# A change to a kernel

A Trainium2 kernel in raw Bass. Each change is traced through the code before it is run; then its result is given, and at the end why.

## The inputs

From the reference program:

~~~python
D_MODEL = 1024
BATCH = 1
SEQ = 256
DEPTH = 1
GLA_HEADS = 4
GLA_DK = 64
GLA_DV = 128
GLA_GATE_RANK = 16
GLA_GATE_TEMP = 16.0
GLA_CHUNK = 64
SWA_HEADS = 8
SWA_KV_HEADS = 2
SWA_HEAD_DIM = 64
SWA_WINDOW = 128
SWA_BLOCK = 128
PEER_HEADS = 8
PEER_N_KEYS = 128
PEER_N_EXPERTS = PEER_N_KEYS * PEER_N_KEYS
PEER_QUERY_DIM = 256
PEER_TOPK = 16
PEER_TOKEN_BLOCK = 128
RMS_EPS = 1e-6
GLA_QK_WIDTH = GLA_HEADS * GLA_DK
GLA_WIDTH = GLA_HEADS * GLA_DV
SWA_WIDTH = SWA_HEADS * SWA_HEAD_DIM
SWA_KV_WIDTH = SWA_KV_HEADS * SWA_HEAD_DIM
MIX_WIDTH = GLA_WIDTH + SWA_WIDTH
IN_WIDTH = 2 * GLA_QK_WIDTH + GLA_WIDTH + GLA_GATE_RANK + GLA_WIDTH + SWA_WIDTH + 2 * SWA_KV_WIDTH
DEPTH_2 = 2
N_HEADS = 8
HEAD_DIM = D_MODEL // N_HEADS
Q_LORA = 256
KV_LORA = 128
IDX_HEADS = 8
IDX_DIM = 64
IDX_TOPK_MAX = 256
N_KV_GROUPS = 2
HEADS_PER_GROUP = N_HEADS // N_KV_GROUPS
CMP_LEN = 32
CMP_STRIDE = 16
CMP_HID = 256
SLC_BLK = 64
N_SLC_MAX = 16
WIN = 512
D_FF = 4 * D_MODEL
Q_BLK = 128
def setup_inputs(seed=0):
    out = dict(first_inputs(seed))
    for name, value in second_inputs(seed + 1).items():
        if name != "x":
            out[name + "_2"] = value
    return out
def setup_inputs(seed=0):
    import zlib
    import numpy as np
    out = dict(_drawn_inputs(seed))
    spreads = {}
    factors = {'norm2_g': 3.291,
     'b_gla_alpha': 2.944,
     'gla_norm_g': 3.818,
     'swa_norm_g': 3.269,
     'g_attn_2': 2.708,
     'g_mlp_2': 15.709,
     'a_g_q_lat_2': 3.11,
     'a_g_kv_lat_2': 8.0,
     'a_g_k_idx_2': 3.164,
     'g_kv_shared_2': 200.0,
     'cmp_pos_k_2': 28.37,
     'g_final_2': 175.449,
     'cmp_pos_v_2': 64.0}
    for name, (base, spread) in spreads.items():
        noise = np.random.default_rng([zlib.crc32(name.encode()), seed]).standard_normal(out[name].shape)
        drawn = base * np.exp(spread * noise) if base else spread * noise
        out[name] = __import__('jax').numpy.asarray(drawn.astype(out[name].dtype))
    for name, factor in factors.items():
        out[name] = (out[name] * factor).astype(out[name].dtype)
    return out
~~~

## The kernel

This version passes the check below. Parts that the changes do not touch are left out, as marked.

~~~python
from contextlib import ExitStack
import concourse.bass as bass
from concourse import mybir
ALU = mybir.AluOpType
ACT = mybir.ActivationFunctionType
F32 = mybir.dt.float32
BF16 = mybir.dt.bfloat16
F32R = mybir.dt.float32r
U32 = mybir.dt.uint32
I32 = mybir.dt.int32
AX = mybir.AxisListType.X
P = 128
T = 256
TT = T // P
D = 1024
C = D // P
# ... lines 17 to 19 left out
GH, GK, GV, CHUNK, SUB = 4, 64, 128, 64, 16
# ... lines 21 to 25 left out
PH, NKEY, TOPK = 8, 128, 16
NH, HD = 8, 128
IH, IDIM, ITOP = 8, 64, 64
QL = 256
# ... lines 30 to 37 left out
SLOT, _n = {}, 0
for _name, _k in _COUNTS:
    SLOT[_name] = _n
# ... lines 41 to 49 left out
USE, _n = {}, 0
for _name, _k in _USES:
    USE[_name] = _n
# ... lines 53 to 68 left out
BODY = 8
_COLS = [("b_ada", 48), ("n1", 8), ("n2", 8), ("b_alpha", 2), ("gla_g", 4), ("swa_g", 4), ("fin", 8),
         ("attn", 16), ("mlp", 16), ("q_lat", 2), ("kv_lat", 1), ("k_idx", 1), ("kv_sh", 8), ("fin2", 8),
# ... lines 72 to 80 left out
NORMS = ["n1", "swa", "gla", "n2", "fin", "attn0", "lat", "mlp0", "attn1", "mlp1", "fin2"]
NORM = {n: i + 1 for i, n in enumerate(NORMS)}
SQUARED = {n: i + 1 for i, n in enumerate(n for n in NORMS if n not in ("fin", "attn0", "lat", "mlp0", "attn1", "mlp1"))}
# ... lines 84 to 91 left out
        for k in ("swa", "dsa", "nsa")}
OUTNO, _outs = [], {}
for _u in UNITS:
    OUTNO.append(_outs.setdefault(_u[:3], len(_outs)))
NSA_OUT = OUTNO[SPAN["nsa"][0]]
SEMS = """c_loaded x_loaded cols_loaded relb_loaded small_loaded xn_ready h_scaled h_chunks h2_sq h2_scaled h2_hi h2_lo consts_made casts_made c_silu ada_used chain_dve chain_act chain_pool slots_used evacs alr_psum
alr_copied z_psum squares sums roots normed la_parts ex_ready ex_done silu_done gla_ops kl_psum kl_copied gla_scores
# ... lines 99 to 105 stand in the diff
cmp_t_copied weights_row_loaded rows_done row_squares row_roots out_ready out_stored""".split()
def build(nc, xT_d, c_d, cols_d, ada_d, weights_d, small_d, alpha_d, keys_d, relb_d, onehot_d, sinks_d, fin_row_d, w1k_d, out_d):
    ctx = ExitStack()
    with ctx:
        place = {"next": -(-nc.sbuf_base // 64) * 64}
        def sb(name, shape, dt=F32, offset=None):
            size = {F32: 4, F32R: 4, BF16: 2}[dt]
# ... lines 113 to 128 left out
        big = sb("big", [P, NKEY, T])
# ... lines 130 to 132 left out
        sq = sb("sq", [P, C, T])
        R = sb("R", [P, 3 * T])
        tk = sb("tk", [P, 2304])
        ones = sb("ones", [P, P])
        ident = sb("ident", [P, P])
# ... lines 138 to 142 left out
        eps = sb("eps", [P, 1])
        stats = sb("stats", [P, 16])
# ... lines 145 to 217 left out
        small = area("back", C, 32)
        cq, ckv, ki = area("back", 2, T), area("back", T), area("back", T)
        qi, qa = area("back", 4, T), area("back", NH, T)
        ckvT = area("back", TT, P)
        wi = area("back", TT, IH)
# ... lines 223 to 231 left out
        HS = area("back", C, T)
# ... lines 233 to 246 left out
        HTb = area("back", C, T)
        act_h, act_l = area_r("act_h", 4, T), area_r("act_l", 4, T)
        pacc = ctx.enter_context(nc.psum_tensor("pacc", [P, C, T], F32))
        paccf = pacc[:, :, :].rearrange("p a b -> p (a b)")
        pu = ctx.enter_context(nc.psum_tensor("pu", [P, 2, 512], F32))
        pm = ctx.enter_context(nc.psum_tensor("pm", [P, 512], F32))
        pn = ctx.enter_context(nc.psum_tensor("pn", [P, 512], F32))
        iota_ps = paccf[:, 3 * 512:3 * 512 + P]
        row_dram = nc.dram_tensor("bias_row", (NH, P, BROW), F32, kind="Internal").ap()
        def slot(n):
            return ring[:, n % RING, :]
        def column(name, i=0):
            return cols[:, COL[name] + i:COL[name] + i + 1]
        def strided(view, dims):
            a = view.ap
            return bass.AP(tensor=view.tensor, offset=view.offset, ap=[list(a[0])] + [list(d) for d in dims])
# ... lines 263 to 265 left out
        def over_columns(col):
            return bass.AP(tensor=col.tensor, offset=col.offset, ap=[list(col.ap[0]), [0, P]])
        def score_psum(u, banks=4):
            return (pm[:, 0:T], pn[:, 0:T], pu[:, 0, 0:T], pu[:, 1, 0:T])[u % banks]
# ... lines 270 to 272 left out
        for wide in (scr, tk, early_h, early_l, kp.rearrange("p a b -> p (a b)")):
            first_rows += [wide[:, k * D:(k + 1) * D] for k in range(2)]
        first_rows += [rs.rearrange("p a b -> p (a b)"), vg.rearrange("p a b c -> p (a b c)")]
        def first_part(n):
            return (n // 2, 2) if n < C else (2 + n // 4, 4)
        def mod_row(n):
            return first_rows[n] if n < 2 * C else aring[:, n % ARING, :]
        def row_bank(h):
            return paccf[:, h % 2 * 512:(h % 2 + 1) * 512]
        def entry(e):
# ... lines 283 to 292 stand in the diff
            return (pu[:, 0, :], pu[:, 1, :], pm[:, :], pn[:, :])[c // 2][:, c % 2 * T:(c % 2 + 1) * T]
        def turned_psum(u):
            at0 = (1024, 1536)[u % 2] if UNITS[u][0] == "nsa" else (512, 1536)[u % 2]
            return paccf[:, at0:at0 + T]
        def out_psum(w, rows):
            if w >= NSA_OUT:
                lane = (w - NSA_OUT) % 8
# ... lines 300 to 308 left out
        def split_high(act, name, k, g=None):
            n = SLOT[name] + k
            act.wait_ge(slot_full[n % RING], tick(g, BODY // RING * 16, 16 * (n // RING + 1)))
            act.wait_ge(s["slots_used"], tick(g, BODY, n - 1))
            for half in halves:
                nc.scalar.activation(ring_hi[:, n % 2, half], ring[:, n % RING, half], ACT.Copy).then_inc(s["split_hi"], 1)
# ... lines 315 to 322 left out
        def _(sp):
            for dst, src, sem in ((cols[:, :], cols_d, "cols_loaded"), (relb[0:NB, :], relb_d, "relb_loaded"),
# ... lines 325 to 327 left out
                sp.dma_start(dst, src).then_inc(s[sem], 16)
# ... lines 329 to 332 left out
            with sp.Fori(1, NSLOT // RING) as g:
                for k in range(RING):
                    sp.wait_ge(s["slots_used"], g * RING + (k + 1 - RING))
# ... lines 336 to 343 left out
        def _(pool):
            n = [0]
            def step(ins):
                n[0] += 1
                ins.then_inc(s["chain_pool"], 1)
                pool.wait_ge(s["chain_pool"], n[0])
# ... lines 350 to 377 left out
            pool.wait_ge(s["slots_used"], SLOT["peer_q"])
            pool.wait_ge(s["x_split"], 2 * XSPLIT["w_out"] + 2)
            pool.wait_ge(s["ada_used"], MOD)
            parts = [(k, min(k + 4, hi)) for lo, hi in ((GATED_FROM, mid_lo), (mid_hi, NKEY)) for k in range(lo, hi, 4)]
# ... lines 382 to 385 left out
            nc.gpsimd.memset(ones_flag, 1.0).then_inc(s["ones_set"], 1)
            with pool.Fori(0, NKEY // BODY) as g:
                for k in range(BODY):
                    split_low(pool, nc.gpsimd, "peer_u", k, g)
            pool.wait_ge(s["x_ready"], 2)
            pool.wait_ge(s["row_stored"], 16)
            for h in range(NH):
                src = bass.AP(tensor=row_dram.tensor, offset=h * P * BROW + P - 1, ap=[[BROW - 1, P], [1, T]])
# ... lines 394 to 399 stand in the diff
                step(nc.gpsimd.tensor_tensor(XT[:, c, :], XT[:, c, :], r_own, ALU.mult))
            for c in range(C):
                last = nc.gpsimd.tensor_scalar(XT[:, c, :], XT[:, c, :], column("fin", c), None, ALU.mult)
            last.then_inc(s["x_ready"], 1)
            step(nc.gpsimd.memset(cmask, 1.0))
            step(nc.gpsimd.memset(blk, 1.0))
            step(nc.gpsimd.affine_select(out=cmask, in_=cmask, compare_op=ALU.is_ge, fill=0.0, base=1 - CL,
# ... lines 407 to 414 left out
            def add_squares(name):
                for c in range(1, C):
                    pool.wait_ge(s["raw_sq"], RAW[name] + c + 1)
                    last = nc.gpsimd.tensor_tensor(ssum, sq[:, 0, :] if c == 1 else ssum, sq[:, c, :], ALU.add)
# ... lines 419 to 440 left out
            pool.wait_ge(s["slots_used"], SLOT["a_o"])
# ... lines 442 to 454 left out
            pool.wait_ge(s["slots_used"], SLOT["mlp1"])
            pool.dma_start(fin_row[:, :], fin_row_d.partition_broadcast(P)).then_inc(s["weights_row_loaded"], 16)
        @block.tensor
        def _(pe):
# ... lines 459 to 461 left out
            def project(n, e, rhs):
                wait_slot(n)
                if e >= 2:
                    pe.wait_ge(s["evacs"], e - 1)
# ... lines 466 to 468 left out
                last.then_inc(s["slots_used"], 1)
            def project_tokens(n, e, lhs, copied=None):
# ... lines 471 to 473 left out
                pe.wait_ge(s["evacs"], e - 1)
                for tt in range(TT):
                    for c in range(C):
                        last = mm(entry(e)[:, tt * P:(tt + 1) * P], lhs[:, c, tt * P:(tt + 1) * P],
                                  slot(n)[:, c * P:(c + 1) * P], start=(c == 0), stop=(c == C - 1))
                        if copied and c == 0 and tt == 0:
                            last.then_inc(s["slots_used"], 1)
                last.then_inc(s["slots_used"], 1)
            def norm_sum(k, chunks=C):
# ... lines 483 to 485 left out
                last.then_inc(s["sums"], 1)
# ... lines 487 to 493 left out
            def up_slot(name, k, e, g, per_round, x=None, xs=(Xh, Xl)):
                n = SLOT[name] + k
                pe.wait_ge(s["evacs"], tick(g, per_round, e - 1))
# ... lines 497 to 547 left out
            def attend(kind, query, keys, values, extra=None, between=None, later=False):
# ... lines 549 to 570 left out
                def products(u):
# ... lines 572 to 657 left out
            for h in range(GH):
                for c in range(NCHUNK):
                    for i in range(NSUB):
                        rows = slice((c % 2) * 64, (c % 2) * 64 + 64)
                        col = ((h // 2) * TT + c // 2) * CHUNK + i * SUB
# ... lines 663 to 726 left out
            for h in range(GH):
                for tt in range(TT):
                    col = 8 + h * TT + tt
                    last = mm((pm, pn)[h // 2][:, (h % 2 * TT + tt) * P:(h % 2 * TT + tt + 1) * P], over_columns(R[:, col:col + 1]),
                              ident[:, :], start=True, stop=True)
            last.then_inc(s["spreads"], 1)
# ... lines 733 to 748 left out
            h2_sums(C - 1).then_inc(s["sums"], 1)
            pe.wait_ge(s["normed"], NORM["gla"])
            pe.wait_ge(s["inverses"], 4)
            for tt in range(TT):
                last = mm(pn[:, tt * P:(tt + 1) * P], over_columns(R[:, tt:tt + 1]), ident[:, :], start=True, stop=True)
            last.then_inc(s["spreads"], 1)
            def first_query():
                n, e = SLOT["peer_q"], USE["peer_q"]
                pe.wait_ge(s["evacs"], e - 1)
# ... lines 758 to 762 left out
                last.then_inc(s["slots_used"], 1)
            def key_scores(i):
                pe.wait_ge(s["evacs"], USE["peer_q"] + i + 1)
# ... lines 766 to 782 left out
            for k in range(LISTS_AT, GATED_FROM):
                up_slot("peer_u", k, USE["peer_u"] + k, None, 0)
                if k == LISTS_AT + 2:
# ... lines 786 to 791 left out
                    last.then_inc(s["lists_psum"], 1)
            with pe.Fori(GATED_FROM // BODY, (GATED_FROM + GROUPS) // BODY) as g:
                for k in range(BODY):
                    up_slot("peer_u", k, USE["peer_u"] + k, g, BODY)
                    pe.wait_ge(s["onehots"], tick(g, BODY, k - GATED_FROM + 1))
                    pe.wait_ge(s["combined"], tick(g, BODY, k - GATED_FROM + 1))
# ... lines 798 to 801 left out
                    last.then_inc(s["products"], 1)
# ... lines 803 to 805 left out
            def open_acc():
                for b in range(2 * 4):
                    last = mm(paccf[:, b * T:(b + 1) * T], zeros[:, 0:P], zeros[:, :], start=(b % 2 == 0), stop=False,
                              skip_group_check=True)
                return last
            def close_acc():
                for b in range(2 * 4):
                    last = mm(paccf[:, b * T:(b + 1) * T], zeros[:, 0:P], zeros[:, :], start=False, stop=True,
                              skip_group_check=True)
                last.then_inc(s["acc_done"], 1)
            pe.wait_ge(s["combined"], GROUPS + 2)
            pe.wait_ge(s["weighted"], GROUPS + 2)
            open_acc()
            with pe.Fori(0, NKEY // BODY) as g:
# ... lines 820 to 824 left out
            def latent_slot(i, ready):
                n = SLOT["a_in"] + i
                wait_slot(n)
                for c in range(C):
                    if ready:
                        pe.wait_ge(s["fin_in"], c + 1)
                    last = mm(latent(i), slot(n)[:, c * P:(c + 1) * P], HTb[:, c, :], start=(c == 0), stop=(c == C - 1))
# ... lines 832 to 867 stand in the diff
                tt, h = i // IH, i % IH
                rows = slice((h % 2) * 64, (h % 2) * 64 + 64)
                if i >= 4:
                    pe.wait_ge(s["rel_relu"], i - 3)
                mm(score_psum(i)[:, 0:(tt + 1) * P], qi[rows, h // 2, tt * P:(tt + 1) * P], ki[rows, 0:(tt + 1) * P],
                   start=True, stop=True).then_inc(s["rel_psum"], 1)
            pe.wait_ge(s["q_in"], 1)
            for i in range(2):
                n = SLOT["uq"] + i
                wait_slot(n)
                for h in range(4):
                    for r in range(2):
                        last = mm(pacc[:, 4 * i + h, :], slot(n)[:, r * 512 + h * P:r * 512 + (h + 1) * P], cq[:, r, :],
                                  start=(r == 0), stop=(r == 1))
                last.then_inc(s["slots_used"], 1)
            pe.wait_ge(s["rel_relu"], TT * IH)
            pe.wait_ge(s["ckv_in"], 1)
            for tt in range(TT):
                last = nc.tensor.transpose(pn[:, tt * P:(tt + 1) * P], ckv[:, tt * P:(tt + 1) * P], ident[:, :])
# ... lines 887 to 890 left out
            for h in range(NH):
                last = mm(pacc[:, h, :], slot(n)[:, h * P:(h + 1) * P], qT[:, h, :], start=True, stop=True)
            last.then_inc(s["slots_used"], 1)
# ... lines 894 to 902 left out
            last.then_inc(s["slots_used"], 1)
# ... lines 904 to 912 left out
            def residual_rows(product):
                for c in range(C):
                    pe.wait_ge(s["evacs"], USE[product] + c + 1)
                    for tt in range(TT):
                        at0 = tt * D + c * P
                        mm(paccf[:, at0:at0 + P], XT[:, c, tt * P:(tt + 1) * P], ident[:, :], start=(c % 4 == 0), stop=False,
                           skip_group_check=True)
# ... lines 920 to 965 left out
            pe.wait_ge(s["normed"], NORM["attn1"])
# ... lines 967 to 1050 left out
        def _(act):
            n = [0]
            def step(ins):
                n[0] += 1
                ins.then_inc(s["chain_act"], 1)
                act.wait_ge(s["chain_act"], n[0])
            def f(out, in_, func, **k):
                return nc.scalar.activation(out, in_, func, **k)
# ... lines 1059 to 1063 left out
            def raw_high(name, c):
                col, at0 = raw_gain[name]
# ... lines 1066 to 1076 left out
            def attend(kind, out_of, between=None, later=False):
# ... lines 1078 to 1095 left out
                def outs(u):
                    if UNITS[u][5]:
                        rows, dst = out_of(u)
# ... lines 1099 to 1128 left out
            for c in range(C):
                act.wait_ge(s["h_scaled"], c + 1)
                f(HTf[:, c, :], HTf[:, c, :], ACT.Identity, bias=mod[:, 2 * c + 1:2 * c + 2],
                  scale=mod[:, 2 * c:2 * c + 1]).then_inc(s["h_chunks"], 1)
# ... lines 1133 to 1187 left out
            for par in range(2):
                dst = og.rearrange("p h (a b t) -> p h a b t", a=2, b=2)[:, :, :, par, :]
# ... lines 1190 to 1192 left out
            act.wait_ge(s["evacs"], USE["w_in"] + 18)
            f(rs, rs, ACT.Silu).then_inc(s["silu_done"], 1)
            act.wait_ge(s["normed"], NORM["swa"])
# ... lines 1196 to 1198 left out
            act.wait_ge(s["sums"], NORM["gla"])
            f(R[:, 8:8 + GH * TT], paccf[:, 0:GH * TT], ACT.Sqrt, scale=1.0 / GV, bias=eps[:, 0:1]).then_inc(s["roots"], 1)
# ... lines 1201 to 1205 left out
            for i in range(4, C - 1):
# ... lines 1207 to 1210 left out
                act.wait_ge(s["evacs"], USE["w_out"] + i + 1)
                for c in (2 * i - 8, 2 * i - 7):
                    f(sq[:, c, :], XT[:, c, :], ACT.Square).then_inc(s["h2_sq"], 1)
            split_high(act, "peer_q", 1)
            act.wait_ge(s["evacs"], USE["w_out"] + C)
            squares(XT[:, C - 2:C, :], sq[:, C - 2:C, :])
            act.wait_ge(s["sums"], NORM["n2"])
            f(R[:, 0:TT].rearrange("p (a b) -> p a b", b=1),
              paccf[:, 0:TT * 512].rearrange("p (a b) -> p a b", b=512)[:, :, 0:1],
              ACT.Sqrt, scale=1.0 / D, bias=eps[:, 0:1]).then_inc(s["roots"], 1)
            for c in range(C):
                act.wait_ge(s["h2_scaled"], c + 1)
                f(Xh[:, c, :], HTf[:, c, :], ACT.Identity, bias=mod[:, 24 + c:25 + c]).then_inc(s["h2_hi"], 1)
# ... lines 1224 to 1240 left out
            def expert_tile(k, g=None):
                act.wait_ge(s["slots_used"], tick(g, BODY, SLOT["peer_u"] + k + 1))
                dst = big[:, k, :] if g is None else big[:, bass.ds(g * BODY + k, 1), :]
                f(dst, entry(USE["peer_u"] + k), ACT.Gelu).then_inc(s["evacs"], 1)
            def gated_tile(k, place, g=None):
                act.wait_ge(s["slots_used"], tick(g, BODY, SLOT["peer_u"] + k + 1))
                act.wait_ge(s["weighted"], tick(g, BODY, k - GATED_FROM + 1))
                f(place, entry(USE["peer_u"] + k), ACT.Gelu).then_inc(s["evacs"], 1)
            def value_slice(k, g=None):
                src = big[:, k, :] if g is None else big[:, bass.ds(g * BODY + k, 1), :]
                f(vh[:, k % 2, :], src, ACT.Copy).then_inc(s["slice_hi"], 1)
# ... lines 1252 to 1258 left out
            f(tk[:, 1024:1280], tk[:, 1024:1280], ACT.Exp).then_inc(s["gates_exp"], 1)
            Rl = R[:, 0:768].rearrange("p (q t) -> p q t", q=3)
            for k in range(LISTS_AT, GATED_FROM):
                split_high(act, "peer_u", k + 2)
                expert_tile(k)
                if k == LISTS_AT + 3:
                    act.wait_ge(s["lists_psum"], 1)
                    for tt in range(TT):
                        last = f(Rl[:, :, tt * P:(tt + 1) * P],
                                 (pm, pn)[tt][:, 0:3 * P].rearrange("p (q t) -> p q t", q=3), ACT.Copy)
                    last.then_inc(s["lists_copied"], 1)
# ... lines 1270 to 1273 left out
            act.wait_ge(s["combined"], GROUPS + 2)
            for k in range(GATED_FROM + GROUPS, NKEY):
                if k + 2 < NKEY:
                    split_high(act, "peer_u", k + 2)
                else:
                    value_slice(k + 2 - NKEY)
                    split_high(act, "peer_v", k + 2 - NKEY)
                gated_tile(k, slab_psum(k))
            act.wait_ge(s["weighted"], NKEY - GATED_FROM + 2)
            with act.Fori(0, NKEY // BODY - 1) as g:
                for k in range(BODY):
                    split_high(act, "peer_v", k + 2, g)
                    value_slice(k + 2, g)
            for k in range(NKEY - BODY, NKEY - 2):
                split_high(act, "peer_v", k + 2)
                value_slice(k + 2)
            act.wait_ge(s["acc_done"], 1)
            f(scr[:, 0:D], paccf[:, 0:D], ACT.Copy).then_inc(s["acc_copied"], 1)
            for c in range(C):
# ... lines 1293 to 1312 stand in the diff
                if i >= 4:
                    act.wait_ge(s["rel_added"], i - 3)
                f(rel[:, i % 4, 0:(tt + 1) * P], score_psum(i)[:, 0:(tt + 1) * P], ACT.Relu).then_inc(s["rel_relu"], 1)
            for i in range(2):
                act.wait_ge(s["slots_used"], SLOT["uq"] + i + 1)
                last = f(qT[:, 4 * i:4 * i + 4, :], pacc[:, 4 * i:4 * i + 4, :], ACT.Copy)
            last.then_inc(s["q_copied"], 1)
            act.wait_ge(s["ckv_psum"], 1)
            f(ckvT, pn[:, 0:T].rearrange("p (a b) -> p a b", a=TT), ACT.Copy).then_inc(s["ckv_copied"], 1)
            act.wait_ge(s["slots_used"], SLOT["uk"] + 1)
            f(qa, pacc[:, :, :], ACT.Copy, scale=float(HD) ** -0.5).then_inc(s["qabs_copied"], 1)
# ... lines 1324 to 1327 left out
            act.wait_ge(s["slots_used"], SLOT["uv"] + 1)
            both_high(pacc)
            split_high(act, "a_o", 1)
            def after_product(product, name):
                for i in range(C):
                    act.wait_ge(s["evacs"], USE[product] + i + 1)
# ... lines 1334 to 1339 left out
            def mlp(name, x_no, tiles):
                root(NORM[name])
                def hidden_tile(k, g=None):
                    j, done = k % 4, (k // BODY) * 4 + k % 4
                    act.wait_ge(s["evacs"], tick(g, 4, USE[name] + done + 1))
# ... lines 1345 to 1367 left out
            for kv in range(2):
                act.wait_ge(s["windows_ready"], 2 * kv + 2)
                f(xk_h[:, kv, :, :], xk[:, kv, :, :], ACT.Copy).then_inc(s["xk_hi"], 1)
            act.wait_ge(s["slots_used"], SLOT["kv"] + 8)
            act.wait_ge(s["normed"], NORM["attn1"])
            both_high(HTb)
            def w1k_high(i):
# ... lines 1375 to 1377 left out
                for half in halves:
                    f(ring_hi[:, (SLOT["w1v"] + i) % 2, half], w1_raw[i][:, half], ACT.Copy).then_inc(s["split_hi"], 1)
# ... lines 1380 to 1384 left out
            def hidden(kv):
                act.wait_ge(s[("w1_used", "slots_used")[kv]], (8, SLOT["w1v"] + 8)[kv])
                f(hgelu[0:2 * NCMP, kv, :], (pm, pn)[kv][0:2 * NCMP, 0:HID], ACT.Gelu_apprx_tanh).then_inc(s["hid_gelu"], 1)
# ... lines 1388 to 1398 left out
            for i in range(C):
# ... lines 1400 to 1407 left out
                elif i == 1:
                    act.wait_ge(s["w2_psum"], 1)
                    f(kc, paccf[:, 0:2 * NCMP], ACT.Copy).then_inc(s["kc_copied"], 1)
# ... lines 1411 to 1435 left out
        def _(dve):
            v = nc.vector
            n = [0]
            def step(ins):
                n[0] += 1
                ins.then_inc(s["chain_dve"], 1)
                dve.wait_ge(s["chain_dve"], n[0])
# ... lines 1443 to 1455 left out
            def attend(kind, bias, filler=None):
# ... lines 1457 to 1469 left out
                def normed(u):
# ... lines 1471 to 1573 left out
            for par in range(2):
                dst = pm_sb.rearrange("p (a b) c d -> p a b c d", b=2)[:, :, par, :, :]
# ... lines 1576 to 1601 left out
            for par in range(2):
                src = paccf[:, 512 + par * 512:1024 + par * 512].rearrange("p (a t) -> p a t", a=2)[:, :, CHUNK:T]
                dst = ogh[:, :, par, CHUNK:T]
# ... lines 1605 to 1643 left out
            def raw_low(name, c):
                col, at0 = raw_gain[name]
# ... lines 1646 to 1652 left out
                    v.tensor_tensor(XT[:, i, :], entry(e), XT[:, i, :], ALU.add).then_inc(s["evacs"], 1)
# ... lines 1654 to 1673 left out
                        v.tensor_tensor(XT[:, i, :], entry(e), XT[:, i, :], ALU.add).then_inc(s["evacs"], 1)
# ... lines 1675 to 1678 left out
                v.tensor_copy(stats[:, 0:1], stats[:, 0:1]).then_inc(s["x_ready"], 1)
# ... lines 1680 to 1687 left out
            v.tensor_copy(stats[:, 0:1], stats[:, 0:1]).then_inc(s["x_ready"], 1)
# ... lines 1689 to 1699 left out
            v.tensor_copy(stats[:, 0:1], stats[:, 0:1]).then_inc(s["normed"], 1)
# ... lines 1701 to 1755 left out
            v.tensor_tensor(g3, g3, strided(mx[:, 0:1], [[1, 16], [0, 16]]), ALU.subtract).then_inc(s["gate_logits"], 1)
# ... lines 1757 to 1759 left out
            v.tensor_tensor(lists[:, 2, :, :].rearrange("p a (h k) -> p (a h) k", k=16), g3,
                            strided(mx[:, 0:1], [[1, 16], [0, 16]]), ALU.mult).then_inc(s["lists_ready"], 1)
            dve.wait_ge(s["lists_copied"], 1)
# ... lines 1763 to 1768 left out
            def second_keys(j, g=None):
# ... lines 1770 to 1773 left out
                last.then_inc(s["onehots"], 1)
            def combine(j, g=None):
                dve.wait_ge(s["products"], tick(g, BODY, j + 1 - (GATED_FROM if g is not None else 0)))
                w = big[:, :, j * 4:j * 4 + 4] if g is None else big[:, :, bass.ds(g * 4 * BODY + (4 * j - 4 * GATED_FROM), 4)]
                dve.wait_ge(s["weighted"], tick(g, BODY, j + 2 - (GATED_FROM if g is not None else 0)))
                v.tensor_tensor(w, (pm, pn)[j % 2][:, :].rearrange("p (t e) -> p e t", t=4), w, ALU.mult)\
                    .then_inc(s["combined"], 1)
            def weigh(k, place, g=None):
                dve.wait_ge(s["evacs"], tick(g, BODY, USE["peer_u"] + k + 1))
                w = big[:, k, :] if g is None else big[:, bass.ds(g * BODY + k, 1), :].rearrange("p a b -> p (a b)")
                v.tensor_tensor(w, place, w, ALU.mult).then_inc(s["weighted"], 1)
# ... lines 1785 to 1788 left out
            v.tensor_copy(stats[:, 0:1], stats[:, 0:1]).then_inc(s["combined"], 2)
            v.tensor_copy(stats[:, 1:2], stats[:, 1:2]).then_inc(s["weighted"], 2)
            dve.wait_ge(s["ones_set"], 1)
# ... lines 1792 to 1795 left out
            dve.wait_ge(s["evacs"], USE["peer_u"] + GATED_FROM)
            with dve.Fori(GATED_FROM // BODY, (GATED_FROM + GROUPS) // BODY - 1) as g:
                for k in range(BODY):
                    combine(k, g)
                    first_keys(k + 2, g)
                    dve.wait_ge(s["combined"], tick(g, BODY, k - GATED_FROM + 3))
                    weigh(k, slab_psum(k), g)
                    second_keys(k + 2, g)
            for j in range(GROUPS - BODY, GROUPS):
# ... lines 1805 to 1807 left out
                dve.wait_ge(s["combined"], j + 3)
# ... lines 1809 to 1811 left out
            for k in range(GATED_FROM + GROUPS, NKEY):
                if k + 2 >= NKEY:
                    slice_low(k + 2 - NKEY)
                    split_low(dve, v, "peer_v", k + 2 - NKEY)
                weigh(k, slab_psum(k))
            dve.wait_ge(s["weighted"], NKEY - GATED_FROM + 2)
            with dve.Fori(0, NKEY // BODY - 1) as g:
                for k in range(BODY):
                    split_low(dve, v, "peer_v", k + 2, g)
# ... lines 1821 to 1834 stand in the diff
                dve.wait_ge(s["fin_x"], c + 1)
                v.tensor_scalar(HTb[:, c, :], XT[:, c, :], fin_col[:, c:c + 1], None, ALU.mult).then_inc(s["fin_in"], 1)
            for c in range(C):
                dve.wait_ge(s["turned"], c // 2 + 1)
                v.scalar_tensor_tensor(XT[:, c, :], turned_acc(c), mod[:, 40 + c:41 + c], XT[:, c, :],
                                       ALU.mult, ALU.add).then_inc(s["fin_x"], 1)
                if c:
                    attn_in(c - 1)
# ... lines 1843 to 1883 stand in the diff
                L = (tt + 1) * P
                dve.wait_ge(s["rel_relu"], i + 1)
                if i % IH:
                    dve.wait_ge(s["rel_added"], i)
                    v.scalar_tensor_tensor(score[:, tt, 0:L], rel[:, i % 4, 0:L], wi[:, tt, h:h + 1], score[:, tt, 0:L],
                                           ALU.mult, ALU.add).then_inc(s["rel_added"], 1)
                else:
                    v.tensor_scalar(score[:, tt, 0:L], rel[:, i % 4, 0:L], wi[:, tt, h:h + 1], None, ALU.mult)\
# ... lines 1892 to 1904 left out
            dve.wait_ge(s["x_ready"], 2)
# ... lines 1906 to 1918 left out
            dve.wait_ge(s["x_ready"], 3)
            v.tensor_copy(stats[:, 0:1], stats[:, 0:1]).then_inc(s["normed"], 2)
# ... lines 1921 to 1923 left out
            def mlp_out(name, k):
                inverse_root(NORM[name])
                v.tensor_copy(stats[:, 0:1], stats[:, 0:1]).then_inc(s["normed"], 1)
                def relu(k, g=None):
                    j, done = k % 4, (k // BODY) * 4 + k % 4
                    dve.wait_ge(s["slots_used"], tick(g, BODY, SLOT[name] + k + 1))
                    v.scalar_tensor_tensor(relu_t[:, j, :], entry(USE[name] + j), 0.0, R[:, 0:T], ALU.max, ALU.mult)\
                        .then_inc(s["evacs"], 1)
# ... lines 1932 to 1953 left out
            dve.wait_ge(s["acc_done"], 2)
# ... lines 1955 to 1961 left out
            def window(i):
                kv, g = i // 2, i % 2
                dve.wait_ge(s["evacs"], USE["kv"] + 4)
# ... lines 1965 to 1967 left out
            def kv_out(i):
                dve.wait_ge(s["slots_used"], SLOT["kv"] + i + 1 + (i >= 8))
                if i < 8:
                    v.tensor_tensor(KV[:, KV_TILES[i], :], entry(USE["kv"] + i), R[:, 0:T], ALU.mult).then_inc(s["evacs"], 1)
                else:
                    v.tensor_copy(KV[:, KV_TILES[i], :], entry(USE["kv"] + i)).then_inc(s["evacs"], 1)
# ... lines 1974 to 2075 left out
def kernel(**inputs):
# ... lines 2077 to 2116 left out
    small = np.concatenate([alr, a_in[:, 448:456], b_in[:, D:]], axis=1).reshape(C, P, 48).transpose(1, 0, 2)
# ... lines 2118 to 2147 left out
~~~

## The check

Each version is built for the chip and then run in the instruction-level simulator with its race detector on. The run must end, and the outputs must be finite and agree with the reference within bounds. A version can fail by a data race, a semaphore race, a deadlock, NaN or inf, wrong values, a read of memory that it has not written, or a refusal by the build. The simulator fills memory that was never written with NaN and refuses most reads of bytes that still belong to an earlier tile.

## Change 1, to the kernel above

~~~diff
--- before.py
+++ after.py
@@ -99,7 +99,7 @@
 gla_scores_masked state_psum states_ready intra_psum inter_psum intra_copied inverses spreads gla_o_ready gla_done att_inverse att_prebias chosen gates_done att_scored
 att_biased att_max att_exp att_normed att_transposed att_copied att_pv att_out peer_scored peer_copied
 peer_read split_hi split_lo split_lo_pool x_hi x_split raw_hi raw_lo raw_sq sum_ready x_chunks slice_hi slice_lo act_hi gate_logits gates_exp lists_ready
-lists_psum lists_copied ones_set onehots products combined weighted acc_copied turned acc_done x_ready fin_x fin_sq fin_in hs_in lat_sq lat_scaled q_in ckv_in widx_psum
+lists_psum lists_copied ones_set onehots products combined weighted acc_copied turned acc_done x_ready fin_x fin_sq fin_in own_spread lat_sq lat_scaled q_in ckv_in widx_psum
 widx_copied rel_psum rel_relu rel_added causal_done relb_spread row_psum row_copied row_stored bias_loaded
 bias_ready q_copied qabs_copied ckv_psum ckv_copied act_tiles hs_ready windows_ready w1_full w1_used xk_hi xk_lo w2_copied w2_psum hid_gelu hid_psum
 hid_copied hid_spread kc_copied vc_ready gate_psum gate_exp cmp_psum cmp_shifted cmp_exp cmp_ready cmp_t
@@ -283,10 +283,13 @@
             return pu[:, e % 2, 0:T]
         def slab_psum(k):
             return (paccf[:, 0:T], paccf[:, 1024:1024 + T])[k % 2] if k < GATED_FROM + GROUPS else (pm, pn)[k % 2][:, 0:T]
-        fin_w = tk[:, 0:D].rearrange("p (a b) -> p a b", b=P)
         fin_col = tk[:, D:D + 2 * C]
-        r_own, r_both, r_both2 = R[:, 0:T], R[:, T:2 * T], R[:, 2 * T:3 * T]
-        lat = tk[:, D + T:D + 4 * T]
+        fin_pair = tk[:, D + 64:D + 64 + 2 * C].rearrange("p (a b) -> p a b", b=2)
+        tok = tk[:, D + 2 * C:D + 2 * C + 16]
+        t_own, t_square, t_both, t_lat, t_idx = tok[:, 0:2], tok[:, 2:4], tok[:, 4:6], tok[:, 6:12], tok[:, 12:14]
+        r_own = R[:, 0:T]
+        def lat_col(tt, q):
+            return t_lat[:, 3 * tt + q:3 * tt + q + 1]
         def latent(i):
             return paccf[:, i * 512:i * 512 + T]
         def turned_acc(c):
@@ -394,6 +397,7 @@
                 pool.dma_start(Bt[:, h, :], src).then_inc(s["bias_loaded"], 16)
             pool.dma_start(small, small_d[:, :, 16:48]).then_inc(s["bias_loaded"], 16)
             pool.wait_ge(s["normed"], NORM["fin"])
+            pool.wait_ge(s["own_spread"], 1)
             pool.wait_ge(s["fin_in"], C)
             pool.wait_ge(s["fin_sq"], C)
             for c in range(C):
@@ -832,36 +836,53 @@
                 last.then_inc(s["slots_used"], 1)
             latent_slot(0, True)
             pe.wait_ge(s["fin_x"], 4)
-            for c in range(C):
-                pe.wait_ge(s["fin_sq"], c + 1)
-                mm(pu[:, 0, 0:T], ones[:, :], sq[:, c, :], start=(c == 0), stop=(c == C - 1), skip_group_check=True)
-                last = mm(pu[:, 1, 0:T], fin_w[:, c, :], sq[:, c, :], start=(c == 0), stop=(c == C - 1), skip_group_check=True)
+            for tt in range(TT):
+                for c in range(C):
+                    pe.wait_ge(s["fin_sq"], c + 1)
+                    last = mm(pu[:, 0, 2 * tt:2 * tt + 2], sq[:, c, tt * P:(tt + 1) * P], fin_pair[:, c, :], start=(c == 0), stop=(c == C - 1))
             last.then_inc(s["sums"], 2)
-            for i in range(1, 4):
-                latent_slot(i, False)
+            def spread_tokens(dst, col):
+                for tt in range(TT):
+                    last = mm(dst[:, tt * P:(tt + 1) * P], over_columns(col(tt)), ident[:, :], start=True, stop=True)
+                return last
+            latent_slot(1, False)
             pe.wait_ge(s["fin_x"], C)
-            pe.wait_ge(s["lat_sq"], 2)
-            mm(pn[:, 0:T], ones[:, :], sq[:, 0, :], start=True, stop=False)
-            mm(pn[:, 0:T], ones[:, :], sq[:, 1, :], start=False, stop=True)
-            pe.wait_ge(s["lat_sq"], 4)
-            mm(pm[:, :], ones[:, :], sq[:, 2:4, :], start=True, stop=True).then_inc(s["sums"], 1)
+            pe.wait_ge(s["inverses"], 5)
+            spread_tokens(pm[:, 0:T], lambda tt: t_own[:, tt:tt + 1]).then_inc(s["spreads"], 1)
+            latent_slot(2, False)
+            latent_slot(3, False)
             n, e = SLOT["q_idx"], USE["q_idx"]
+            def index_query(j):
+                for r in range(2):
+                    last = mm(pu[:, (e + j // 2) % 2, j % 2 * T:(j % 2 + 1) * T], slot(n)[:, r * 512 + j * P:r * 512 + (j + 1) * P], cq[:, r, :],
+                              start=(r == 0), stop=(r == 1))
+                return last
+            def index_weight(tt):
+                for c in range(C):
+                    last = mm(pm[:, tt * 8:tt * 8 + 8], HTb[:, c, tt * P:(tt + 1) * P], small[:, c, 0:8],
+                              start=(c == 0), stop=(c == C - 1))
+                return last
             wait_slot(n)
             pe.wait_ge(s["roots"], NORM["attn0"])
             pe.wait_ge(s["evacs"], USE["a_in"] + 2)
-            for j in range(4):
-                for r in range(2):
-                    last = mm(pu[:, (e + j // 2) % 2, j % 2 * T:(j % 2 + 1) * T], slot(n)[:, r * 512 + j * P:r * 512 + (j + 1) * P], cq[:, r, :],
-                              start=(r == 0), stop=(r == 1))
-            last.then_inc(s["slots_used"], 1)
+            index_query(0)
+            index_query(1)
+            pe.wait_ge(s["lat_sq"], 4)
+            for tt in range(TT):
+                for q, i in ((0, 0), (0, 1), (1, 2), (2, 3)):
+                    last = mm(pn[:, 3 * tt + q:3 * tt + q + 1], sq[:, i, tt * P:(tt + 1) * P], ones[:, 0:1], start=(i != 1), stop=(i != 0))
+            last.then_inc(s["sums"], 1)
+            index_query(2)
+            index_query(3).then_inc(s["slots_used"], 1)
             pe.wait_ge(s["bias_loaded"], 16 * (NH + 1))
-            pe.wait_ge(s["hs_in"], 1)
-            pe.wait_ge(s["lat_scaled"], 1)
-            for tt in range(TT):
-                for c in range(C):
-                    last = mm(pm[:, tt * 8:tt * 8 + 8], HS[:, c, tt * P:(tt + 1) * P], small[:, c, 0:8],
-                              start=(c == 0), stop=(c == C - 1))
-            last.then_inc(s["widx_psum"], 1)
+            pe.wait_ge(s["own_spread"], 1)
+            index_weight(0)
+            pe.wait_ge(s["inverses"], 6)
+            spread_tokens(pn[:, 0:T], lambda tt: lat_col(tt, 2))
+            spread_tokens(pn[:, T:2 * T], lambda tt: lat_col(tt, 0))
+            spread_tokens(paccf[:, 1024 + T:1024 + 2 * T], lambda tt: lat_col(tt, 1)).then_inc(s["spreads"], 1)
+            index_weight(1).then_inc(s["widx_psum"], 1)
+            pe.wait_ge(s["lat_scaled"], 2)
             pe.wait_ge(s["evacs"], e + 2)
             pe.wait_ge(s["widx_copied"], 1)
             for i in range(TT * IH):
@@ -1293,20 +1314,30 @@
                 act.wait_ge(s["fin_x"], c + 1)
                 f(sq[:, c, :], XT[:, c, :], ACT.Square).then_inc(s["fin_sq"], 1)
             act.wait_ge(s["sums"], NORM["attn0"])
-            f(r_own, pu[:, 0, 0:T], ACT.Sqrt, scale=1.0 / D, bias=eps[:, 0:1]).then_inc(s["roots"], 1)
+            f(t_own, strided(pu[:, 0, 0:1], [[2, TT]]), ACT.Sqrt, scale=1.0 / D, bias=eps[:, 0:1]).then_inc(s["roots"], 1)
             def latent_square(i):
                 act.wait_ge(s["slots_used"], SLOT["a_in"] + i + 1)
                 f(sq[:, i, :], latent(i), ACT.Square).then_inc(s["lat_sq"], 1)
             act.wait_ge(s["normed"], NORM["fin"])
-            f(r_both, r_both, ACT.Sqrt, scale=1.0 / D, bias=eps[:, 0:1]).then_inc(s["roots"], 1)
-            for i in range(4):
+            f(t_both, t_both, ACT.Sqrt, scale=1.0 / D, bias=eps[:, 0:1]).then_inc(s["roots"], 1)
+            latent_square(0)
+            act.wait_ge(s["spreads"], 5)
+            f(r_own, pm[:, 0:T], ACT.Copy).then_inc(s["own_spread"], 1)
+            for i in range(1, 4):
                 latent_square(i)
             act.wait_ge(s["lat_scaled"], 1)
-            f(lat[:, T:3 * T], lat[:, T:3 * T], ACT.Sqrt, scale=1.0 / P, bias=eps[:, 0:1])
-            f(lat[:, 0:T], lat[:, 0:T], ACT.Sqrt, scale=1.0 / QL, bias=eps[:, 0:1]).then_inc(s["roots"], 1)
+            f(strided(t_lat[:, 1:2], [[3, TT], [1, 2]]), strided(t_lat[:, 1:2], [[3, TT], [1, 2]]), ACT.Sqrt, scale=1.0 / P, bias=eps[:, 0:1])
+            f(strided(t_lat[:, 0:1], [[3, TT]]), strided(t_lat[:, 0:1], [[3, TT]]), ACT.Sqrt, scale=1.0 / QL,
+              bias=eps[:, 0:1]).then_inc(s["roots"], 1)
+            act.wait_ge(s["slots_used"], SLOT["q_idx"] + 1)
+            for j in range(2):
+                f(qi[:, 2 * j:2 * j + 2, :], pu[:, (USE["q_idx"] + j) % 2, :].rearrange("p (a b) -> p a b", a=2), ACT.Copy)\
+                    .then_inc(s["evacs"], 1)
+            act.wait_ge(s["inverses"], 6)
             act.wait_ge(s["widx_psum"], 1)
-            f(wi, pm[:, 0:TT * IH].rearrange("p (a b) -> p a b", a=TT), ACT.Copy,
-              scale=float(IH) ** -0.5 * float(IDIM) ** -0.5).then_inc(s["widx_copied"], 1)
+            for tt in range(TT):
+                last = f(wi[:, tt, :], pm[:, tt * IH:(tt + 1) * IH], ACT.Identity, scale=t_idx[:, tt:tt + 1])
+            last.then_inc(s["widx_copied"], 1)
             for i in range(TT * IH):
                 tt = i // IH
                 act.wait_ge(s["rel_psum"], i + 1)
@@ -1821,14 +1852,11 @@
                     slice_low(k + 2, g)
             step(v.tensor_tensor(fin_col[:, 0:C], cols[:, COL["fin"]:COL["fin"] + C], cols[:, COL["attn"]:COL["attn"] + C], ALU.mult))
             step(v.tensor_tensor(fin_col[:, C:2 * C], cols[:, COL["fin"]:COL["fin"] + C], cols[:, COL["fin"]:COL["fin"] + C], ALU.mult))
-            def squared_weights(c):
-                v.tensor_scalar(fin_w[:, c, :], ones[:, :], fin_col[:, C + c:C + c + 1], None, ALU.mult)
+            v.memset(fin_pair[:, :, 0:1], 1.0)
+            v.tensor_copy(fin_pair[:, :, 1:2], fin_col[:, C:2 * C].rearrange("p (a b) -> p a b", b=1))
             for k in range(NKEY - BODY, NKEY - 2):
                 split_low(dve, v, "peer_v", k + 2)
                 slice_low(k + 2)
-                squared_weights(k - (NKEY - BODY))
-            squared_weights(C - 2)
-            squared_weights(C - 1)
             dve.wait_ge(s["acc_done"], 1)
             v.tensor_copy(scr[:, D:2 * D], paccf[:, D:2 * D]).then_inc(s["acc_copied"], 1)
             def attn_in(c):
@@ -1843,41 +1871,36 @@
             attn_in(C - 1)
             v.tensor_copy(stats[:, 0:1], stats[:, 0:1]).then_inc(s["x_ready"], 1)
             dve.wait_ge(s["roots"], NORM["fin"])
-            step(v.reciprocal(r_own, r_own))
-            step(v.tensor_tensor(r_both2, r_own, r_own, ALU.mult))
-            v.tensor_tensor(r_both, pu[:, 1, 0:T], r_both2, ALU.mult).then_inc(s["normed"], 1)
+            v.reciprocal(t_own, t_own).then_inc(s["inverses"], 1)
+            dve.wait_ge(s["inverses"], 5)
+            step(v.tensor_tensor(t_square, t_own, t_own, ALU.mult))
+            v.tensor_tensor(t_both, strided(pu[:, 0, 1:2], [[2, TT]]), t_square, ALU.mult).then_inc(s["normed"], 1)
             dve.wait_ge(s["roots"], NORM["attn0"])
-            step(v.reciprocal(r_both, r_both))
-            step(v.tensor_tensor(r_both, r_both, r_own, ALU.mult))
-            step(v.tensor_tensor(r_both2, r_both, r_both, ALU.mult))
+            step(v.reciprocal(t_both, t_both))
+            step(v.tensor_tensor(t_both, t_both, t_own, ALU.mult))
+            step(v.tensor_tensor(t_square, t_both, t_both, ALU.mult))
             for i in range(2):
                 dve.wait_ge(s["lat_sq"], i + 1)
-                v.scalar_tensor_tensor(cq[:, i, :], latent(i), column("q_lat", i), r_both, ALU.mult, ALU.mult)\
-                    .then_inc(s["evacs"], 1)
-            dve.wait_ge(s["fin_in"], C)
-            for c in range(C):
-                last = v.tensor_tensor(HS[:, c, :], HTb[:, c, :], r_both, ALU.mult)
-            last.then_inc(s["hs_in"], 1)
+                v.tensor_scalar(cq[:, i, :], latent(i), column("q_lat", i), None, ALU.mult).then_inc(s["evacs"], 1)
             dve.wait_ge(s["lat_sq"], 4)
-            v.scalar_tensor_tensor(ki, latent(3), column("k_idx"), r_both, ALU.mult, ALU.mult).then_inc(s["evacs"], 1)
-            v.scalar_tensor_tensor(ckv, latent(2), column("kv_lat"), r_both, ALU.mult, ALU.mult).then_inc(s["evacs"], 1)
+            v.tensor_scalar(ki, latent(3), column("k_idx"), None, ALU.mult).then_inc(s["evacs"], 1)
+            v.tensor_scalar(ckv, latent(2), column("kv_lat"), None, ALU.mult).then_inc(s["evacs"], 1)
             dve.wait_ge(s["sums"], NORM["lat"])
-            v.tensor_tensor(lat[:, T:3 * T].rearrange("p (a b) -> p a b", a=2), pm[:, :].rearrange("p (a b) -> p a b", a=2),
-                            strided(r_both2[:, 0:1], [[0, 2], [1, T]]), ALU.mult)
-            step(v.tensor_tensor(lat[:, 0:T], pn[:, 0:T], r_both2, ALU.mult))
-            v.tensor_copy(stats[:, 0:1], stats[:, 0:1]).then_inc(s["lat_scaled"], 1)
+            for tt in range(TT):
+                last = v.tensor_scalar(t_lat[:, 3 * tt:3 * tt + 3], pn[:, 3 * tt:3 * tt + 3], t_square[:, tt:tt + 1], None, ALU.mult)
+            last.then_inc(s["lat_scaled"], 1)
+            dve.wait_ge(s["roots"], NORM["lat"])
+            step(v.reciprocal(t_lat, t_lat))
+            for tt in range(TT):
+                last = v.tensor_scalar(t_lat[:, 3 * tt:3 * tt + 3], t_lat[:, 3 * tt:3 * tt + 3], t_both[:, tt:tt + 1], None, ALU.mult)
+            step(last)
+            v.scalar_tensor_tensor(t_idx, strided(t_lat[:, 0:1], [[3, TT]]), float(IH) ** -0.5 * float(IDIM) ** -0.5, t_both,
+                                   ALU.mult, ALU.mult).then_inc(s["inverses"], 1)
             dve.wait_ge(s["evacs"], USE["a_in"] + 4)
-            dve.wait_ge(s["roots"], NORM["lat"])
-            step(v.reciprocal(lat[:, 2 * T:3 * T], lat[:, 2 * T:3 * T]))
-            v.tensor_tensor(ki, ki, lat[:, 2 * T:3 * T], ALU.mult)
-            step(v.reciprocal(lat[:, 0:T], lat[:, 0:T]))
-            dve.wait_ge(s["slots_used"], SLOT["q_idx"] + 1)
-            for j in range(2):
-                v.tensor_tensor(qi[:, 2 * j:2 * j + 2, :], pu[:, (USE["q_idx"] + j) % 2, :].rearrange("p (a b) -> p a b", a=2),
-                                strided(lat[:, 0:1], [[0, 2], [1, T]]), ALU.mult).then_inc(s["evacs"], 1)
-            v.tensor_tensor(cq, cq, strided(lat[:, 0:1], [[0, 2], [1, T]]), ALU.mult).then_inc(s["q_in"], 1)
-            step(v.reciprocal(lat[:, T:2 * T], lat[:, T:2 * T]))
-            v.tensor_tensor(ckv, ckv, lat[:, T:2 * T], ALU.mult).then_inc(s["ckv_in"], 1)
+            dve.wait_ge(s["spreads"], 6)
+            v.tensor_tensor(ki, ki, pn[:, 0:T], ALU.mult).then_inc(s["lat_scaled"], 1)
+            v.tensor_tensor(ckv, ckv, paccf[:, 1024 + T:1024 + 2 * T], ALU.mult).then_inc(s["ckv_in"], 1)
+            v.tensor_tensor(cq, cq, strided(pn[:, T:T + 1], [[0, 2], [1, T]]), ALU.mult).then_inc(s["q_in"], 1)
             dve.wait_ge(s["widx_copied"], 1)
             for i in range(TT * IH):
                 tt, h = i // IH, i % IH
~~~

### Trace

1. Hunks in order.
   - SEMS: `hs_in` is replaced by `own_spread`.
   - Views: `fin_w`, `r_both`, `r_both2` and `lat` go. `fin_pair` (tk 1088..1103) and `tok` (tk 1040..1055) come. `fin_col` stays at tk 1024..1039.
   - Pool: gains a wait on `own_spread`.
   - PE: token sums in pu bank 0 columns 0..3, own spread in pm[0:256], latent sums in pn[0:6], index weights read from `HTb` into pm[0:16], three spreads into pn[0:256], pn[256:512] and paccf 1280..1535, then a wait on `lat_scaled` 2.
   - ACT: roots on token columns, `r_own` copied from pm, `qi` copied from pu with `evacs`, `wi` scaled by `t_idx`.
   - DVE: writes `fin_pair`, does token arithmetic, and multiplies `ki`, `ckv` and `cq` by the PSUM spreads.

2. tk columns. 1024..1039, 1040..1055 and 1088..1103 are disjoint. `t_own` is tok 0:2, `t_square` 2:4, `t_both` 4:6, `t_lat` 6:12, `t_idx` 12:14, all inside 16. The earlier gates in 1024:1280 feed the lists, which are done before the value loop. `fin_pair` is written after `step` completes `fin_col`, and before any DVE `fin_x` increment. PE reads it after `fin_sq`, which needs `fin_x`. This closes.

3. Fin sums. With stationary `sq[:, c, tt*P:(tt+1)*P]` and moving [128,2], the output is [token, 2]: the plain sum and the weighted sum. tt=0 runs c=0..7 to its end, then tt=1's start clears bits of bank 0 only, not finished data. pu bank 0 held turned c=0,1, and `fin_x` 4 has been waited for. `sums` goes 4 to 6, equal to NORM["attn0"].

4. Do the counts of `inverses` and `spreads` fit? The printed n2 spread waits `inverses` 4, so four norms precede and 5 and 6 are the new ones. The matching earlier `spreads` increments are partly left out. Printed ones fit 4 before, 5 and 6 here.

5. First chain. ACT reads pu columns 0 and 2 and raises `roots` to 5. DVE takes the reciprocal (`inverses` 5), waits for it, squares with `step`, reads pu columns 1 and 3, and raises `normed` to 5. ACT takes the root of `t_both` (`roots` 6). PE meanwhile does latent 1 and waits `fin_x` 8 before pm, whose turned c=4,5 are then read. It spreads `t_own`. ACT copies it to `r_own` and raises `own_spread`, and Pool reads it after that. No cycle: ACT waits `spreads` 5, which needs only `inverses` 5 and latent 1.

6. q_idx. PE waits `roots` 6 and `evacs` a_in+2. DVE's two `cq` writes need `lat_sq` 1 and 2, both available after latent 1. Queries 0 and 1 fill one pu bank and 2 and 3 the other. Bank 0's sums have been read, since `roots` 6 follows `normed` 5. The latent sums read sq 0..3 after `lat_sq` 4. For q=0, i=0 starts and i=1 stops; q=1 and 2 are single matmuls. `sums` reaches 7.

7. Algebra. DVE forms sum times `t_square`, ACT takes the root with 1/P for q=1,2 and 1/QL for q=0, DVE inverts and multiplies by `t_both`. That restores both factors for unscaled `cq`, `ckv` and `ki`. q=2 is latent 3 (`ki`), q=0 `cq`, q=1 latent 2 (`ckv`), matching the three spreads. `qi` now lacks a positive per-token factor. It passes through Relu and returns in `wi` through `t_idx`, which also carries `t_both` for `HTb`. Values agree up to rounding.

8. Can ACT's `qi` increments of `evacs` satisfy DVE's wait for a_in+4 in place of `ki` and `ckv`? ACT has first waited `lat_scaled` 1, which DVE raises behind both on its strict FIFO. The count order is 4 DVE increments, then 2 from ACT. Not a semaphore race.

9. pm again. `index_weight(0)` follows the wait for `own_spread`, so ACT's copy has finished. ACT reads pm[0:16] after `widx_psum`, and rel product 0 writes pm after `widx_copied`. `small` is covered by `bias_loaded`. `HTb` is read longer than before. Its placement relative to other "back" areas is left out, so nothing is claimed there.

10. pn and pacc bank 2 before the spreads. DVE has read pn[0:6] and latent 2, and ACT latent 2, before `inverses` 6. PE waits that. Closed on that side.

11. Who frees pn after the spreads? DVE issues `ki` from pn[0:256] with `lat_scaled` 2, then `ckv` from paccf 1280.., then
    `v.tensor_tensor(cq, cq, strided(pn[:, T:T + 1], [[0, 2], [1, T]]), ALU.mult).then_inc(s["q_in"], 1)`.
    So pn columns 256..511 are still read two instructions after `lat_scaled` 2. PE waits `lat_scaled` 2, `evacs` e+2 and `widx_copied` 1, then runs the rel loop. i=0 goes to pm; i=1 goes to `score_psum(1)` = pn[:, 0:128]. There is no `rel_relu` wait below i=4, and `q_in` is waited only after the loop.

12. Does another wait order `cq` before i=1 indirectly? `evacs` e+2 comes from ACT's `qi` copies, which need `lat_scaled` 1 and `slots_used`. `widx_copied` comes from ACT after `inverses` 6 and `widx_psum`; neither needs `cq`. `lat_scaled` 2 comes before `cq` issues. `rel_added` is not involved for i=1. Nothing orders them.

13. Is that a conflict, given disjoint columns 0..127 and 256..511? pn is 512 fp32, one 2 KiB bank, and all quadrants are touched by both. The Trainium skill's PSUM page states that a TensorE write with a VectorE read in one bank and quadrant collides even at disjoint columns, and that guarding must be by bank. The old code had no such overlap: its last pn read, `lat[:, 0:T]` from pn, preceded `lat_scaled`, which PE waited for.

14. How close is it? After the spread, DVE needs roughly 0.4 + 0.4 + 0.7 µs. PE needs eight small fp32 matmuls, two ACT instructions and rel 0 first, perhaps about 2 µs. The overlap may not occur on a nominal schedule, but no semaphore forbids it.

15. bank 2: uq's write to pacc bank 2 waits `q_in`, raised after `ckv` on the FIFO, so it is ordered. `ckv` transposes wait `ckv_in`.

16. Weighing: arithmetic, counts and waits otherwise hold. The one fault is the pn bank, read for `cq` while rel product 1 may write it. A detector judging by order and bank would report it first; one judging only bytes or actual overlap might not. The forecast is a data race.

Verdict before the run: it fails with a data race (chance of passing: 35 in 100).

### Result

The version failed with a data race.

~~~text
PsumBankConflict: PSUM bank conflict (core 0): PE WRITE(pn) and the earlier DVE READ(pn) both use PSUM bank 7, partitions 0-31, and nothing orders them: the earlier instruction is DVE instruction #1470 and engine PE is only synchronized with DVE instructions through #1468.
Prior Instruction I-10368 : DVE TensorTensor out=[dt.float32@big_52_set+6400:[[32768, 128], [1, 512]]] in=[dt.float32@big_52_set+6400:[[32768, 128], [1, 512]], dt.float32@pn_set+256:[[512, 128], [0, 2], [1, 256]]] op=AluOpType.mult  update:S[q_in]++1
Current Instruction I-3428 :  PE Matmult out=[dt.float32@pn_set:[[512, 128], [1, 128]]] in=[dt.float32@big_52_set+2104320:[[32768, 64], [1, 128]], dt.float32@big_52_set+2104576:[[32768, 64], [1, 128]]] start_tensor_calc=True stop_tensor_calc=True tile_size=(64, 128) tile_position=(64, 0)  update:S[rel_psum]++1
~~~

## Trying a fix

Steps 11 to 13 found it. The prior `READ(pn)`, #1470, is the `cq` multiply from `pn_set+256`; #1468 is `ki`, which raises `lat_scaled` to 2; the PE write is rel product 1. The repair issues `ki` last, so that count also covers `ckv` and `cq`, and `q_in` still covers `ckv`.

~~~diff
--- before.py
+++ after.py
@@ -1899,7 +1899,7 @@
             dve.wait_ge(s["evacs"], USE["a_in"] + 4)
             dve.wait_ge(s["spreads"], 6)
-            v.tensor_tensor(ki, ki, pn[:, 0:T], ALU.mult).then_inc(s["lat_scaled"], 1)
             v.tensor_tensor(ckv, ckv, paccf[:, 1024 + T:1024 + 2 * T], ALU.mult).then_inc(s["ckv_in"], 1)
             v.tensor_tensor(cq, cq, strided(pn[:, T:T + 1], [[0, 2], [1, T]]), ALU.mult).then_inc(s["q_in"], 1)
+            v.tensor_tensor(ki, ki, pn[:, 0:T], ALU.mult).then_inc(s["lat_scaled"], 1)
             dve.wait_ge(s["widx_copied"], 1)
             for i in range(TT * IH):
~~~

PE waits for `lat_scaled` 2 before every rel product, and that increment now follows both reads of `pn` and the read of pacc bank 2. No count changes, and the three multiplies need only `spreads` 6 and `evacs`, so no cycle arises. What remains is a fault that the first one hid: the longer reads of `HTb`, whose placement is left out, or values moved by rounding in the index scores. A pass is likelier than not. Chance of passing: 77 in 100.

The patched version passed the check.

The pass confirms that no unordered `pn` access is left and that neither `HTb` nor rounding, both only risks in the forecast, fails the check; the patched version was not run on a chip. The patch cures the fault. It gives up an overlap: product 0, which writes `pm` and of the three multiplies needs only `ki`, now also waits for those of `ckv` and `cq`. With the old order of the multiplies, PE's wait for `q_in` moved to before product 1 would order the same pair and keep that overlap; this was not run.

## Why change 1 failed

The deciding rule is the one that the Trainium skill's PSUM page gives: guard by bank × quadrant, not by address. Before the change DVE's last read of pn, for `lat[:, 0:T]`, came before its increment of `lat_scaled`, and PE waited for that count.

A chip can be harmed: the page measures a TensorE write against a VectorE access in one bank and quadrant raising `PSUM_COLLISION`, with wrong read data. Whether these two overlap in time there is not run.

The trace in hindsight. Steps 11 to 13 decided it. Step 6 has a false claim: `lat_sq` 1 and 2 are "both available after latent 1". The second also needs `spreads` 5 and the copy to `r_own`, which ACT issues before `latent_square(1)`; no deadlock follows, since PE issues that spread before its `evacs` wait. Step 4's earlier `spreads` count and step 9's placement of `HTb` rested on left-out lines; the patched version, which leaves both as they were, passed. Step 14's timing was an estimate, not run. The result settles step 16's doubt: the checker judges by bank and order, not by bytes or actual overlap.

To carry over. When a broadcast operand is moved from SBUF into a PSUM bank, list every later read of that bank and check that the next TensorE write to any column of it in the same quadrants is ordered, directly or through other waits, after the last of those reads on each reading engine, not only after the first.
